# A change to a kernel

A Trainium2 kernel in Tile. Each change is traced through the code before it is run; then its result is given, and at the end why.

## The inputs

From the reference program:

~~~python
D_MODEL = 1024
BATCH = 1
SEQ = 512
DEPTH = 2
HEAD_DIM = 64
N_Q_HEADS = 8
N_KV_HEADS = 2
GQA_GROUP = N_Q_HEADS // N_KV_HEADS
WINDOW = 128
ROPE_THETA = 10000.0
RET_HEADS = 4
RET_QK_DIM = 128
RET_V_DIM = 2 * RET_QK_DIM
RET_CHUNK = 128
RET_THETA = 10000.0
D_FF = 4 * D_MODEL
EPS = 1e-6
ATT_Q = N_Q_HEADS * HEAD_DIM
ATT_KV = N_KV_HEADS * HEAD_DIM
RET_QK = RET_HEADS * RET_QK_DIM
RET_V = RET_HEADS * RET_V_DIM
SPLIT_SIZES = (ATT_Q, ATT_KV, ATT_KV, RET_QK, RET_QK, RET_V, RET_V, D_MODEL, D_MODEL)
W_IN = sum(SPLIT_SIZES)
SPLIT_POINTS = tuple(int(v) for v in np.cumsum(SPLIT_SIZES)[:-1])
GRID_W = 64
CTX_LEN = 256
D_MIX = D_MODEL
D_MLSTM = D_MIX // 2
D_NA = D_MIX - D_MLSTM
H_MLSTM = D_MLSTM // HEAD_DIM
H_NA = D_NA // HEAD_DIM
N_GATE = 4 * H_MLSTM
D_IN = 4 * D_MLSTM + 3 * D_NA + N_GATE
MLSTM_CHUNK = 64
NA_ROWS_MAX = 8
NA_COLS = 16
D_FF_2 = 4 * D_MODEL
N_MOD = 6
ROPE_BASE = 10000.0
F_BIAS_LO = 3.0
F_BIAS_HI = 6.0
_drawn_inputs = setup_inputs
def setup_inputs(seed=0):
    out = dict(first_inputs(seed))
    for name, value in second_inputs(seed + 1).items():
        if name != "x":
            out[name + "_2"] = value
    return out
def setup_inputs(seed=0):
    import zlib
    import numpy as np
    out = dict(_drawn_inputs(seed))
    spreads = {}
    factors = {'sinks': 6.938,
     'norm1_g_2': 5.777,
     'mlstm_norm_g_2': 8.0,
     'rpb_2': 8.0,
     'norm2_g_2': 4.381,
     'final_g_2': 2.844}
    for name, (base, spread) in spreads.items():
        noise = np.random.default_rng([zlib.crc32(name.encode()), seed]).standard_normal(out[name].shape)
        drawn = base * np.exp(spread * noise) if base else spread * noise
        out[name] = jnp.asarray(drawn.astype(out[name].dtype))
    for name, factor in factors.items():
        out[name] = (out[name] * factor).astype(out[name].dtype)
    return out
~~~

## The kernel

This version passes the check below. Parts that the changes do not touch are left out, as marked.

~~~python
import itertools
import numpy as np
import concourse.bass as bass
from concourse import mybir
F32 = mybir.dt.float32
F32R = mybir.dt.float32r
AF = mybir.ActivationFunctionType
ALU = mybir.AluOpType
AX = mybir.AxisListType
PSUM = bass.MemoryType.PSUM
NEG = -1.0e30
EPS = 1e-6
T = 512
D = 1024
KT = 8
# ... lines 16 to 74 left out
def woven(main, nmain, side, nside):
    j = 0
    for i, _ in enumerate(main):
# ... lines 78 to 86 left out
def run(*gens):
    for g in gens:
        for _ in g:
            pass
def mesh(*parts):
    order = sorted(((i + 0.5) / n, k) for k, (_, n) in enumerate(parts) for i in range(n))
    for _, k in order:
# ... lines 94 to 110 left out
class Net:
# ... lines 112 to 114 left out
        self.A = A
        self.out = out
        self.n = 0
    def nm(self, base):
        self.n += 1
        return f"{base}_{self.n}"
# ... lines 121 to 124 left out
    def t(self, pool, shape, dt=F32, tag=None, bufs=None):
        tag = tag or self.nm("t")
        kw = {} if bufs is None else {"bufs": bufs}
        return pool.tile(shape, dt, name=self.nm(tag), tag=tag, **kw)
    def u(self, n=T, dt=F32):
        return self.t(self.up, [128, T], dt, "u")[:, :n]
# ... lines 131 to 145 left out
    def split(self, src, n=T, into=None):
        nc = self.nc
        hi, lo = into or self.pair(n)
        nc.scalar.activation(hi, src, AF.Copy)
        nc.vector.tensor_tensor(lo, src, hi.bitcast(F32), op=ALU.subtract)
        return hi, lo
    def scaled_split(self, src, g):
        nc = self.nc
        hi, lo = self.pair(T)
        nc.scalar.activation(hi, src, AF.Copy, scale=g)
        nc.vector.scalar_tensor_tensor(lo, src, g, hi.bitcast(F32), op0=ALU.mult, op1=ALU.subtract)
        return hi, lo
    def w_load(self, ap, kt, cols):
        st = self.t(self.wp, [128, 2048], F32, "wst", 2)
        v = st[:, : kt * cols].rearrange("p (k c) -> p k c", k=kt)
        self.nc.sync.dma_start(out=v, in_=ap.rearrange("(k p) c -> p k c", p=128))
        return v
    def w_split(self, v, kt, cols):
# ... lines 164 to 168 left out
        nc.scalar.activation(h, v, AF.Copy)
        nc.vector.tensor_tensor(l, v, h.bitcast(F32), op=ALU.subtract)
        return h, l
    def w_tiles(self, ap, kt):
        C = ap.shape[1]
        per = 2048 // (kt * 128)
        for c0 in range(0, C, per * 128):
            n = min(per * 128, C - c0)
            v = self.w_load(ap[:, c0 : c0 + n], kt, n)
# ... lines 178 to 186 left out
        ps = self.ps("g")[:, :n]
# ... lines 188 to 191 left out
    def products(self, ap, xs, n, kt, sink, order=None, lead=False):
        tiles = enumerate(self.w_tiles(ap, kt) if hasattr(ap, "shape") else ap)
        if lead:
            (_, a), (_, b) = next(tiles), next(tiles)
            ps = [self.ps("g")[:, :n] for _ in range(2)]
# ... lines 197 to 208 left out
    def tok_products(self, ap, xs, nb, evac):
# ... lines 210 to 212 left out
        for k0 in range(0, KT, kper):
            v = self.w_load(ap[k0 * 128 : (k0 + kper) * 128, :], kper, cols)
            ws.append(self.w_split(v, kper, cols))
        mm = self.nc.tensor.matmul
        for b in range(nb):
            ps = self.ps("g")[:, :cols]
            bs = slice(b * 128, (b + 1) * 128)
            for k in range(KT):
# ... lines 221 to 224 left out
                mm(out=ps, lhsT=xs[k][1][:, bs], rhs=wh[:, kk], start=False, stop=k == KT - 1)
            evac(b, ps)
            yield
    def sq_acc(self, acc, src, first, n=T, eng=None):
        nc = self.nc
        if first:
            nc.scalar.activation(acc, src, AF.Square)
        else:
            s = self.u(n)
            nc.scalar.activation(s, src, AF.Square)
            (eng or nc.vector).tensor_tensor(acc, acc, s, op=ALU.add)
    def rstd_cols(self, col, v, n):
        nc = self.nc
        sh = list(col.shape)
        m, y, t = [self.t(self.sp, [128, 16], F32, f"rs{i}", 2)[:, : sh[1]] for i in range(3)]
        V = nc.vector
        I32 = mybir.dt.int32
        V.tensor_scalar(m, v, 1.0 / n, EPS, op0=ALU.mult, op1=ALU.add)
        V.tensor_scalar(y.bitcast(I32), m.bitcast(I32), -0.5, 1597463007.0, op0=ALU.mult, op1=ALU.add)
        for i in range(3):
            V.tensor_tensor(t, y, y, op=ALU.mult)
            V.scalar_tensor_tensor(t, t, -0.5, m, op0=ALU.mult, op1=ALU.mult)
            V.scalar_tensor_tensor(col if i == 2 else y, t, 1.5, y, op0=ALU.add, op1=ALU.mult)
    def tok_sums(self, ps, accs, nb):
        mm = self.nc.tensor.matmul
        for b in range(nb):
            for i, a in enumerate(accs):
                mm(out=ps[:, b : b + 1], lhsT=a[:, b * 128 : (b + 1) * 128], rhs=self.ones[:, 0:1],
                   start=i == 0, stop=i == len(accs) - 1)
    def bcast(self, ps, col, nb):
        for b in range(nb):
            self.nc.tensor.matmul(out=ps[:, b * 128 : (b + 1) * 128],
                                  lhsT=col[:, b : b + 1].broadcast_to([128, 128]),
                                  rhs=self.ident, start=True, stop=True)
    def rms_end(self, acc, square=False, n=T):
        nc = self.nc
        nb = n // 128
        ps = self.ps("t")
        self.tok_sums(ps, [acc], nb)
        col = self.t(self.sp, [128, 4], F32, "rc", 2)
        self.rstd_cols(col[:, 0:nb], ps[:, 0:nb], D)
        src = col
        if square:
            src = self.t(self.sp, [128, 4], F32, "rc2", 2)
# ... lines 269 to 274 left out
    def transposes(self, srcs, n):
        for k in range(KT):
# ... lines 277 to 281 left out
    def load_tokens(self, ap, n):
        srcs = [[self.u(), self.u()] for _ in range(n // 128)]
# ... lines 284 to 287 left out
    def get_x(self, d, n=T):
        src = self.packed(n)
        xs = []
        for k in range(KT):
# ... lines 292 to 294 left out
    def put_x(self, xs, d):
        for k in range(KT):
# ... lines 297 to 305 left out
    def rotate(self, ps, cos, sin, kind, scale=1.0):
        nc = self.nc
        z, zs = self.u(), self.u()
        nc.scalar.activation(z, ps, AF.Copy, scale=scale)
# ... lines 310 to 312 left out
        nc.vector.tensor_tensor(z, z, zs, op=ALU.add)
        return z
    def key_pairs(self, z, p0, n):
# ... lines 316 to 318 left out
        nc.scalar.activation(h2[0:64], src, AF.Copy)
        nc.scalar.activation(h2[64:128], src, AF.Copy)
# ... lines 321 to 324 left out
    def query_stack(self, z, p0, n, perm=None):
# ... lines 326 to 332 left out
        nc.scalar.activation(a, src, AF.Copy)
        nc.vector.tensor_tensor(b, src, a.bitcast(F32), op=ALU.subtract)
        return qs
    def consts(self):
        nc, A = self.nc, self.A
        cp = self.cp
        self.ident = self.t(cp, [128, 128])
        nc.sync.dma_start(out=self.ident, in_=A["c_id"])
        self.ones = self.t(cp, [128, 1])
        nc.gpsimd.memset(self.ones, 1.0)
    def attention(self, zq, zk, av, sink8, ao):
# ... lines 344 to 354 left out
        def scores(i):
# ... lines 356 to 359 left out
            k0 = (b + 1 - nb) * 128
            S = self.ps("s").rearrange("p (j k) -> p j k", j=2)
            mx, den, nm = [self.t(self.bp, [128, 2], F32, tag, 4) for tag in ("mx", "den", "nm")]
            ss = self.u().rearrange("p (j k) -> p j k", j=2)
            for j in range(2):
                lq = qs[p][j][:, b * 128 : (b + 1) * 128]
                mm(out=S[:, j, :nk], lhsT=lq, rhs=kh[:, k0 : k0 + nk], start=True, stop=False)
                mm(out=S[:, j, :nk], lhsT=lq, rhs=kl[:, k0 : k0 + nk], start=False, stop=True)
            s8 = sink8[:, 2 * p : 2 * p + 2]
            for j in range(2):
                V.tensor_tensor_reduce(ss[:, j, :nk], S[:, j, :nk], self.band[:, 256 - nk :], 1.0,
                                       s8[:, j : j + 1], ALU.add, ALU.max, mx[:, j : j + 1])
            V.tensor_scalar(nm, mx, -0.125, None, op0=ALU.mult)
            V.tensor_tensor(mx, s8, mx, op=ALU.subtract)
            for j in range(2):
                nc.scalar.activation(ss[:, j, :nk], ss[:, j, :nk], AF.Exp, bias=nm[:, j : j + 1], scale=0.125,
                                     accum_out=den[:, j : j + 1])
            nc.scalar.activation(mx, mx, AF.Exp, scale=0.125)
            V.tensor_tensor(den, den, mx, op=ALU.add)
            V.reciprocal(den, den)
            nc.scalar.activation(ss[:, 0, :nk], ss[:, 0, :nk], AF.Copy, scale=den[:, 0:1])
            V.tensor_scalar(ss[:, 1, :nk], ss[:, 1, :nk], den[:, 1:2], None, op0=ALU.mult)
            units[i] = (nb, k0, ss)
        def turn(i):
            nb, k0, ss = units[i]
            pt = self.ps("t")
            for c in range(nb):
                for j in range(2):
                    nc.tensor.transpose(pt[:, (2 * c + j) * 128 : (2 * c + j + 1) * 128],
                                        ss[:, j, c * 128 : (c + 1) * 128], self.ident)
            P = self.u()
            if i % 2 == 0:
                nc.scalar.activation(P[:, : 256 * nb], pt[:, : 256 * nb], AF.Copy)
            else:
                V.tensor_copy(P[:, : 256 * nb], pt[:, : 256 * nb])
            units[i] = (nb, k0, P)
        def values(i):
            p, b = divmod(i, 4)
            nb, k0, P = units.pop(i)
# ... lines 399 to 401 left out
            for c in range(nb):
                for j in range(2):
                    mm(out=outs[p][64 * j : 64 * j + 64, 128 * b : 128 * b + 128], lhsT=av[:, k0 // 128 + c, g : g + 64],
# ... lines 405 to 408 left out
    def retention(self, h, q, k, v, gate, rt):
# ... lines 410 to 421 left out
        for e in range(2):
# ... lines 423 to 427 left out
            nc.scalar.activation(r, ps, AF.Copy)
# ... lines 429 to 431 left out
            if e:
                nc.vector.tensor_tensor(s, s, sq[0], op=ALU.add)
            yield
        ps = self.ps("o")
        self.tok_sums(ps, sq[1:], 4)
        col = self.t(self.sp, [128, 4], F32, "rc", 2)
# ... lines 438 to 451 left out
        nc.vector.tensor_tensor(z, ps, row, op=ALU.mult)
# ... lines 453 to 458 left out
        nc.vector.tensor_tensor(z, ps, row, op=ALU.mult)
        nc.scalar.activation(z, z, AF.Sigmoid)
        return z
    def mlp(self, w1, w2, xs, n, done, parts=4):
        nc = self.nc
        F = FF // parts
        for q in range(parts):
# ... lines 466 to 471 left out
            yield from self.products(w1[:, q * F : (q + 1) * F], xs, n, KT, up)
            yield from self.products(w2[q * F : (q + 1) * F, :], us, n, F // 128, lambda m, ps: done(q, m, ps))
    def first_block(self):
        nc, A = self.nc, self.A
        with self.pool("b1") as self.bp:
            self.consts()
            gm = self.gm = self.t(self.cp, [128, 5, KT])
            rows = self.u()
            for i, (nm, l) in enumerate((("g_mix", 0), ("g_mix", 1), ("g_mlp", 0), ("g_mlp", 1), ("g_final", None))):
# ... lines 481 to 486 left out
            acc = self.u()
            tiles = self.w_tiles(A["w_in"][0][:, 0:640], KT)
            xs, hs = [], []
            def use(k):
                hs.append(self.scaled_split(xs[k], gm[:, 0, k : k + 1]))
                self.sq_acc(acc, xs[k], k == 0, eng=nc.gpsimd if k < KT - 2 else nc.vector)
# ... lines 493 to 499 left out
            use(KT - 1)
            self.band = self.t(self.bp, [128, 256])
            self.dec = self.t(self.bp, [128, 4, T])
            sink8 = self.t(self.bp, [128, 16])
            def later(l):
                nc.sync.dma_start(out=self.band, in_=A["c_band"])
                nc.sync.dma_start(out=sink8,
                                  in_=A["sinks"].rearrange("l h -> (l h)").unsqueeze(0).broadcast_to([128, 16]))
# ... lines 508 to 510 left out
            nx, acc, hs = self.hybrid(0, acc, hs, gm, sink8[:, 0:8], chain([first], tiles), later)
            xs, acc, hs = self.hybrid(1, acc, hs, gm, sink8[:, 8:16], self.w_tiles(A["w_in"][1][:, 0:640], KT), idle)
        return xs, acc
    def final_norm(self, xs, acc, hx):
        _, row = self.rms_end(acc)
        yield
        acc = self.u()
        for k in range(KT):
            self.nc.vector.scalar_tensor_tensor(xs[k], xs[k], self.gm[:, 4, k : k + 1], row, op0=ALU.mult, op1=ALU.mult)
            self.sq_acc(acc, xs[k], k == 0)
            yield
        yield from self.modulate(xs, acc, self.mods[0], 0, 0, T, hx)
        self.put_x(xs, self.xd)
    def hybrid(self, l, acc, hs, gm, sink8, tiles, later):
        nc, A = self.nc, self.A
        w_in = A["w_in"][l]
        col, row = self.rms_end(acc)
        rot = self.t(self.bp, [128, 4, T], F32, "rot", 1)
# ... lines 529 to 531 left out
        nc.gpsimd.tensor_tensor(rot[:, 2:4], rot[:, 2:4], row.unsqueeze(1).broadcast_to([128, 2, T]), op=ALU.mult)
        z = []
        run(self.products(tiles, hs, T, KT, lambda i, ps: z.append(self.rotate(ps, rot[:, 0], rot[:, 1], 0))))
        later(l)
        av = self.t(self.bp, [128, 4, 128], F32, "av", 1)
        run(self.tok_products(w_in[:, 640:768], hs, 4,
                              lambda b, ps: nc.scalar.activation(av[:, b], ps, AF.Copy, scale=col[:, b : b + 1])))
        qk, vs = [], []
        def projections():
            for h in range(4):
                for o in (768, 1280):
                    yield from self.products(
                        w_in[:, o + 128 * h : o + 128 * h + 128], hs, T, KT,
                        lambda i, ps: qk.append(self.split(self.rotate(ps, rot[:, 2], rot[:, 3], 1))))
                v = self.t(self.bp, [128, 4, 256], F32, "rv", 4)
                vs.append(v)
                yield from self.tok_products(
                    w_in[:, 1792 + 256 * h : 2048 + 256 * h], hs, 4,
                    lambda b, ps: nc.scalar.activation(v[:, b], ps, AF.Copy, scale=col[:, b : b + 1]))
        ao = []
        weave(projections(), 24, self.attention(z[:4], z[4], av, sink8, ao), 22)
        rt, gates, sg = [], [], []
        def ret_gates(h):
            return self.products(w_in[:, 2816 + 256 * h : 3072 + 256 * h], hs, T, KT,
                                 lambda i, ps: gates.append(self.silu_gate(ps, row)))
        def mix_gates(m):
            for o in (3840, 4864):
                yield from self.products(w_in[:, o + 128 * m : o + 128 * m + 256], hs, T, KT,
                                         lambda i, ps: sg.append(self.sig_gate(ps, row)))
# ... lines 561 to 567 left out
        for m in range(0, KT, 2):
            if m:
                run(mix_gates(m))
            g4 = sg[2 * m : 2 * m + 4]
            cs = slice(128 * m, 128 * m + 256)
            w4 = self.w_tiles(A["w_a"][l][:, cs], 4)
            w8 = self.w_tiles(A["w_b"][l][:, cs], KT)
            for j in range(2):
                pa = self.gemm_t(next(w4), ao, T, 4)
                nc.vector.tensor_tensor(g4[j], g4[j], pa, op=ALU.mult)
                pb = self.gemm_t(next(w8), rt, T, KT)
                nc.vector.tensor_tensor(g4[2 + j], g4[2 + j], pb, op=ALU.mult)
                nc.vector.tensor_tensor(g4[j], g4[j], g4[2 + j], op=ALU.add)
                into = None
                if m < 4:
                    two = self.t(self.bp, [128, 4, 256], F32, "rv", 4).bitcast(F32R)
                    into = [two[:, 2 * i : 2 * i + 2].rearrange("p b e -> p (b e)") for i in range(2)]
                mx.append(self.split(g4[j], into=into))
        xs = self.get_x(self.xd)
        acc = self.u()
        hs = []
        def add_mix(m, ps):
            nc.vector.tensor_tensor(xs[m], xs[m], ps, op=ALU.add)
            hs.append(self.scaled_split(xs[m], gm[:, 2 + l, m : m + 1]))
            self.sq_acc(acc, xs[m], m == 0)
        run(self.products(A["w_out"][l], mx, T, KT, add_mix))
        _, r2 = self.rms_end(acc, square=True)
        acc2 = self.u()
        nxt = []
        def done(q, m, ps):
            t = self.u()
            nc.vector.tensor_tensor(t, ps, r2, op=ALU.mult)
            nc.vector.tensor_tensor(xs[m], xs[m], t, op=ALU.add)
            if q == 3:
                if l == 0:
                    nxt.append(self.scaled_split(xs[m], gm[:, 1, m : m + 1]))
                self.sq_acc(acc2, xs[m], m == 0)
        side = self.modulation(l)
        if l == 1:
            side = chain(side, self.ctx_start())
        weave(self.mlp(A["w_up"][l], A["w_down"][l], hs, T, done), 56, side, 24 + 10 * l)
        if l == 0:
            self.put_x(xs, self.xd)
        return xs, acc2, nxt
    def token_major(self, xs, m):
        nc = self.nc
        x, y = self.u(), self.u()
        nc.scalar.activation(x, xs[m], AF.Copy, scale=self.vc[:, 1, 16 + m : 17 + m])
        ps = self.ps("s")
        for b in range(4):
            nc.tensor.transpose(ps[:, b * 128 : (b + 1) * 128], x[:, b * 128 : (b + 1) * 128], self.ident)
        nc.scalar.activation(y, ps, AF.Copy)
        return y.rearrange("p (b f) -> p b f", b=4)
    def store_y(self, ys, acc):
        nc = self.nc
        ps = self.ps("t")
        self.tok_sums(ps, [acc], 4)
        col = self.t(self.sp, [128, 4], F32, "rc", 2)
        self.rstd_cols(col, ps[:, 0:4], D)
        for m, y in enumerate(ys):
            if m % 4 == 3:
                nc.gpsimd.tensor_tensor(y, y, col.unsqueeze(2).broadcast_to([128, 4, 128]), op=ALU.mult)
            elif m % 4 == 1:
                for b in range(4):
                    nc.scalar.activation(y[:, b], y[:, b], AF.Copy, scale=col[:, b : b + 1])
            else:
                nc.vector.tensor_tensor(y, y, col.unsqueeze(2).broadcast_to([128, 4, 128]), op=ALU.mult)
            nc.sync.dma_start(out=self.out[0, :, m * 128 : (m + 1) * 128].rearrange("(b p) f -> p b f", p=128), in_=y)
    def vec_cols(self):
        nc, A = self.nc, self.A
        self.vc = self.t(self.cp, [128, 2, 128])
        rows = self.u()
        nc.gpsimd.memset(rows[:, 0:256], 0.0)
        dma = nc.sync.dma_start
        for l in range(2):
            dma(out=rows[48 * l : 48 * l + 48, 0:128], in_=A["b_ada_2"][l].rearrange("(m p) -> m p", p=128))
        for i, nm in enumerate(("norm1_g_2", "norm2_g_2")):
            dma(out=rows[96 + 16 * i : 112 + 16 * i, 0:128], in_=A[nm].rearrange("l (m p) -> (l m) p", p=128))
        dma(out=rows[0:8, 128:256], in_=A["c_2"][0].rearrange("(m p) -> m p", p=128))
        dma(out=rows[8:16, 128:256], in_=A["c_ctx_2"].rearrange("(m p) -> m p", p=128))
        dma(out=rows[16:24, 128:256], in_=A["final_g_2"].rearrange("(m p) -> m p", p=128))
        ps = self.ps("t")
# ... lines 650 to 693 stand in the diff
        sh = lambda k: mod[:, 24 * which + k, c : c + 1]
        sc = lambda k: mod[:, 24 * which + 8 + k, c : c + 1]
        if n != T:
            h = self.t(self.hp, [128, KT, 2, n], F32R, "hc", 1)
        ts = {}
        def scale(k):
            ts[k] = self.u(n)
            nc.scalar.activation(ts[k], xs[k], AF.Copy, scale=sc(k))
        def mult(k):
            (nc.gpsimd if k % 2 else nc.vector).tensor_tensor(ts[k], ts[k], row, op=ALU.mult)
        def parts(k):
            t = ts.pop(k)
            hi, lo = self.pair(n) if n == T else (h[:, k, 0], h[:, k, 1])
            nc.scalar.activation(hi, t, AF.Identity, bias=sh(k))
            nc.vector.scalar_tensor_tensor(lo, t, sh(k), hi.bitcast(F32), op0=ALU.add, op1=ALU.subtract)
            hs.append((hi, lo))
        yield from staged(KT, scale, mult, parts)
    def gate_weights(self, w_in, l):
        nc, A = self.nc, self.A
        raw = self.u(256).rearrange("p (k c) -> p k c", k=KT)
        nc.sync.dma_start(out=raw, in_=w_in[:, 3584:3616].rearrange("(k p) c -> p k c", p=128))
        st = self.t(self.wp, [128, 2048], F32, "wst", 2)[:, :1024].rearrange("p (k c) -> p k c", k=KT)
        nc.gpsimd.memset(st, 0.0)
        for i in range(4):
            nc.gpsimd.tensor_copy(st[:, :, 32 * i : 32 * i + 8], raw[:, :, 8 * i : 8 * i + 8])
        bias = self.t(self.bp, [128, 1], F32, "gb", 2)
        nc.gpsimd.memset(bias, 0.0)
        for i in range(4):
            nc.sync.dma_start(out=bias[32 * i : 32 * i + 8, :], in_=A["b_gate_2"][l, 8 * i : 8 * i + 8].unsqueeze(1),
                              allow_slow_non_contiguous=True)
        return self.w_split(st, KT, 128), bias
    def gate_rows(self, ps, bias, n, m0, res):
        nc = self.nc
        nch = n // 128
        V = nc.vector
        row = lambda: self.u(n)[0:64]
        ig = row()
        V.tensor_scalar(ig, ps[0:64], bias[0:64], None, op0=ALU.add)
        fz = row()
        V.tensor_scalar(fz, ps[64:128], bias[64:128], None, op0=ALU.add)
        yield
        e = row()
        nc.scalar.activation(e, fz, AF.Abs)
        nc.scalar.activation(e, e, AF.Exp, scale=-1.0)
        s = row()
        V.tensor_scalar(s, e, 2.0, None, op0=ALU.add)
        V.reciprocal(s, s)
        V.tensor_tensor(s, s, e, op=ALU.mult)
        V.tensor_tensor(e, s, s, op=ALU.mult)
        p = row()
        V.tensor_scalar(p, e, 1.0 / 15.0, None, op0=ALU.mult)
        yield
        for k in (13, 11, 9, 7, 5, 3):
            V.scalar_tensor_tensor(p, p, 1.0 / k, e, op0=ALU.add, op1=ALU.mult)
        V.scalar_tensor_tensor(p, p, 1.0, s, op0=ALU.add, op1=ALU.mult)
        V.tensor_scalar(fz, fz, 0.0, None, op0=ALU.min)
        V.scalar_tensor_tensor(fz, p, -2.0, fz, op0=ALU.mult, op1=ALU.add)
        yield
        m, b = row(), row()
        nc.gpsimd.memset(m, 0.0)
        nc.gpsimd.memset(b, 0.0)
        rst = row()
        nc.sync.dma_start(out=rst, in_=self.A["c_rst"][:, :n])
        fw, bw = slice(0, 8), slice(32, 40)
        i_fw = 0.0 if m0 is None else m0[fw]
        i_bw = 0.0 if m0 is None else m0[bw]
        V.tensor_tensor_scan(m[fw], fz[fw], ig[fw], i_fw, op0=ALU.add, op1=ALU.max)
        V.tensor_tensor_scan(m[bw, ::-1], fz[bw, ::-1], ig[bw, ::-1], i_bw, op0=ALU.add, op1=ALU.max)
        V.tensor_tensor_scan(b[fw], rst[fw], fz[fw], 0.0, op0=ALU.mult, op1=ALU.add)
        V.tensor_tensor_scan(b[bw, ::-1], rst[bw, ::-1], fz[bw, ::-1], 0.0, op0=ALU.mult, op1=ALU.add)
        yield
        a = row()
        V.tensor_tensor(a, b, m, op=ALU.subtract)
        e1 = self.u(n)
        e2 = self.u(n)
        V.tensor_tensor(e1[0:64], ig, b, op=ALU.subtract)
        pe = self.t(self.bp, [64, 2, 4], F32, "pe", 2)
        nc.gpsimd.memset(pe, 0.0)
        if m0 is not None:
            V.tensor_copy(pe[fw, 0, 0:1], m0[fw])
# ... lines 774 to 781 left out
        mb = lambda i: pe[:, i, 0:nch].unsqueeze(2).broadcast_to([64, nch, 128])
        tmp = row()
        V.tensor_tensor(g(tmp), g(a), mb(0), op=ALU.add)
        nc.scalar.activation(e1[64:128], tmp, AF.Exp)
        V.tensor_tensor(g(tmp), g(e1[0:64]), mb(1), op=ALU.add)
        nc.scalar.activation(e2[0:64], tmp, AF.Exp)
        nc.scalar.activation(e2[64:128], m, AF.Exp, scale=-1.0)
        we = self.t(self.bp, [64, 4], F32, "we", 2)
# ... lines 790 to 792 left out
        mend = self.t(self.bp, [64, 1], F32, "mend", 2)
# ... lines 794 to 801 left out
    def gate_cols(self, rows, n):
# ... lines 803 to 806 left out
        cols = self.t(self.bp, [128, 4, 4, 2, 8], F32, "gcols", 2)
        for c in range(nch):
            ps2 = self.ps("t")
            for i, e_ in enumerate((e1, e2)):
                nc.tensor.transpose(ps2[:, 128 * i : 128 * i + 128], e_[:, 128 * c : 128 * c + 128], self.ident)
            nc.scalar.activation(cols[:, c], ps2[:, :256].rearrange("p (q d h) -> p q d h", q=4, d=2)[:, :, :, 0:8], AF.Copy)
# ... lines 813 to 820 left out
        wc = self.t(self.bp, [128, 8, 4], F32, "wc", 2)
        V.tensor_copy(wc[:, :, 0:nch], psw[:, 0 : 8 * nch].rearrange("p (i c) -> p i c", c=nch))
        return dr, cols, wc, mend
    def states(self, s, n, C, st):
# ... lines 825 to 827 left out
        _, cols, wc, _ = s["gates"]
        nch = n // 128
        if st is not None:
            new = st["C"] = self.t(self.bp, [128, 4, 2, 65], F32, "C", 1)
        kt, vw = {}, {}
        rows = [(slice(64 * h, 64 * h + 64), slice(65 * h, 65 * h + 65)) for h in range(2)]
        def turn(p):
# ... lines 835 to 838 left out
            nc.scalar.activation(kt[p], ps[:, :n], AF.Copy)
            hs = slice(2 * p, 2 * p + 2)
            vw[p] = [self.t(self.bp, [128, 4, 2, 65], F32, "vw", 3) for _ in range(2)]
            for d in range(2):
                nc.gpsimd.tensor_tensor(vw[p][d][:, 0:nch], va[:, :, hs],
                                        cols[:, 0:nch, 2, d, hs].unsqueeze(3).broadcast_to([128, nch, 2, 65]), op=ALU.mult)
        def chain_(p):
            S = self.sb[p % 2]
            for d in range(2):
# ... lines 848 to 859 left out
                for i, c in enumerate(order if st is not None else order[:-1]):
                    for r, e in rows:
                        dst = S[r, d, order[i + 1], e] if i < nch - 1 else new[r, p, d]
                        V.scalar_tensor_tensor(dst, S[r, d, c, e], wc[r, 2 * p + d, c : c + 1], ps[r, 65 * c : 65 * c + 65],
                                               op0=ALU.mult, op1=ALU.add)
# ... lines 865 to 868 left out
    def mlstm(self, s, n, C, st, so, ys):
# ... lines 870 to 872 left out
        dr, cols, _, _ = s["gates"]
# ... lines 874 to 879 left out
        def weights(i):
# ... lines 881 to 883 left out
            for j in range(2):
                nc.sync.dma_start(out=W[:, j].rearrange("p c t -> p (c t)"),
                                  in_=dr[0, r + j : r + j + 1, 128 * c0 : 128 * c0 + 256].broadcast_to([128, 256]))
            wf = W.rearrange("p j c t -> p (j c) t")
            nc.gpsimd.tensor_tensor(wf, wf, self.tri[:, d].unsqueeze(1).broadcast_to([128, 4, 128]), op=ALU.add)
# ... lines 889 to 893 left out
        def prepare(i):
# ... lines 895 to 898 left out
            for e in range(2):
                wb = self.u(n)
                for h in range(2):
                    r = 32 * e + 2 * p + h
                    nc.sync.dma_start(out=wb[64 * h : 64 * h + 64], in_=dr[1, r : r + 1, :n].broadcast_to([64, n]))
# ... lines 904 to 906 left out
        def scores(i):
            p, c0, d = at(i)
            if d == 0:
                S = Ss[i] = [self.ps("s") for _ in range(2)]
# ... lines 911 to 919 left out
        def outs(i):
# ... lines 921 to 928 left out
            den = self.t(self.bp, [128, 2, 2], F32, "mden", 3)
# ... lines 930 to 932 left out
            rb = den.unsqueeze(3).broadcast_to([128, 2, 2, 64])
# ... lines 934 to 938 left out
            else:
                tv = self.u(256).rearrange("p (c j e) -> p c j e", j=2, e=64)
                V.tensor_tensor(tv, o[:, :, :, 0:64], rb, op=ALU.mult)
                nc.gpsimd.tensor_tensor(dst, dst, tv, op=ALU.add)
# ... lines 943 to 953 left out
    def head_norm(self, H, p, so, n):
# ... lines 955 to 959 left out
        wide = lambda ap: ap.unsqueeze(2).broadcast_to([128, nh, 64])
        mu, var, rs = [self.t(self.bp, [128, 8], F32, tag, 2)[:, :nh] for tag in ("mu", "var", "hrs")]
        V.tensor_reduce(mu, hv, axis=AX.X, op=ALU.add)
        V.tensor_scalar(mu, mu, -1.0 / 64, None, op0=ALU.mult)
        V.tensor_tensor(hv, hv, wide(mu), op=ALU.add)
        sq = self.u(n)
        nc.scalar.activation(sq, H, AF.Square)
        V.tensor_reduce(var, sq.rearrange("p (h e) -> p h e", e=64), axis=AX.X, op=ALU.add)
# ... lines 968 to 972 left out
    def out_gate(self, w, hs, n, l, so):
        nc = self.nc
        mg = self.u()
        nc.sync.dma_start(out=mg, in_=self.A["mlstm_norm_g_2"][l].unsqueeze(0).broadcast_to([128, T]))
        so += [self.u() for _ in range(n // 128)]
# ... lines 978 to 983 left out
    def proj(self, w, hs, n, res, scale=1.0):
        src = self.packed(n)
        def sink(i, ps):
            res.append(next(src))
            self.nc.scalar.activation(res[-1], ps, AF.Copy, scale=scale)
        return self.products(w, hs, n, KT, sink)
    def v_aug(self, w, hs, n, st):
        nc = self.nc
        nch = n // 128
        va = st["va"] = self.t(self.bp, [128, 4, 8, 65], F32, "va", 1)[:, :nch]
        nc.gpsimd.memset(va[:, :, :, 64:65], 1.0)
        for c0 in range(0, T, 256):
            yield from self.tok_products(
                w[:, c0 : c0 + 256], hs, nch,
                lambda b, ps: nc.scalar.activation(va[:, b, c0 // 64 : c0 // 64 + 4, 0:64],
                                                   ps.rearrange("p (h e) -> p h e", e=64), AF.Copy))
    def na_finish(self, po, n, perm, ys):
# ... lines 1001 to 1004 left out
        nc.scalar.activation(a, s, AF.Copy)
        nc.vector.tensor_tensor(b, s, a.bitcast(F32), op=ALU.subtract)
        ys.append((hi, lo))
    def na_scale(self, P, den, on_act):
        nc = self.nc
        nc.vector.reciprocal(den, den)
        if on_act:
            nc.scalar.activation(P, P, AF.Copy, scale=den)
        else:
            nc.vector.tensor_scalar(P, P, den, None, op0=ALU.mult)
    def na_ctx(self, zq, zk, vc, ys):
# ... lines 1016 to 1023 left out
        def scores(i):
# ... lines 1025 to 1030 left out
            mx, den = [self.t(self.bp, [128, 2], F32, tag, 4)[:, 0:1] for tag in ("nmx", "nden")]
            nc.vector.tensor_reduce(mx, S, axis=AX.X, op=ALU.max)
            nc.vector.tensor_scalar(mx, mx, -1.0, None, op0=ALU.mult)
            P = units[i] = self.u(256)
            nc.scalar.activation(P, S, AF.Exp, bias=mx, accum_out=den)
            self.na_scale(P, den, i % 2)
        def turn(i):
            P = units[i]
            pt = self.ps("t")
            for c in range(2):
                nc.tensor.transpose(pt[:, 128 * c : 128 * c + 128], P[:, 128 * c : 128 * c + 128], self.ident)
            PT = units[i] = self.u(256)
            nc.vector.tensor_copy(PT, pt[:, 0:256])
        def values(i):
# ... lines 1045 to 1051 left out
            for c in range(2):
                for j in range(2):
                    mm(out=outs[p][64 * j : 64 * j + 64, 128 * b : 128 * b + 128],
                       lhsT=vc[c][:, 128 * p + 64 * j : 128 * p + 64 * j + 64], rhs=PT[j][:, 128 * c : 128 * c + 128],
# ... lines 1056 to 1059 left out
    def bias_table(self, l, h):
        nc = self.nc
        raw = self.t(self.bp, [128, 8, 32], F32, "braw", 2)
# ... lines 1063 to 1067 left out
        tb = self.t(self.bp, [128, 768], F32, "btab", 2)
        rv = raw[:, ::-1, ::-1]
        o = 0
        for c0, w in ((16, 16), (8, 8), (8, 8), (0, 16), (16, 16), (0, 16), (8, 8), (16, 8)):
            d = lambda ap: ap[:, o : o + 8 * w].rearrange("p (r c) -> p r c", r=8)
            nc.gpsimd.tensor_tensor(d(tb), rv[:, :, c0 : c0 + w], d(self.win), op=ALU.add)
            o += 8 * w
        return tb
    def na_x(self, l, zq, zk, V, zkc, vc, ys):
# ... lines 1077 to 1098 left out
        def scores(i):
# ... lines 1100 to 1106 left out
            mx, den = [self.t(self.bp, [128, 2], F32, tag, 4) for tag in ("nmx", "nden")]
            c = 256
            for (n, hi), (_, lo) in zip(patch(kh, v0, v1), patch(kl, v0, v1)):
# ... lines 1110 to 1112 left out
            nc.vector.tensor_reduce(mx[:, 0:1], S[:, 0:256], axis=AX.X, op=ALU.max)
            nc.vector.tensor_tensor_reduce(S[:, 256:512], S[:, 256:512], tb[:, o : o + 256], 1.0, mx[:, 0:1],
                                           ALU.add, ALU.max, mx[:, 1:2])
            nc.vector.tensor_scalar(mx[:, 1:2], mx[:, 1:2], -1.0, None, op0=ALU.mult)
            P = units[i] = self.u()
            nc.scalar.activation(P, S, AF.Exp, bias=mx[:, 1:2], accum_out=den[:, 0:1])
            self.na_scale(P, den[:, 0:1], i % 2)
        def turn(i):
            P = units[i]
            pt = self.ps("t")
            for c in range(4):
                nc.tensor.transpose(pt[:, 128 * c : 128 * c + 128], P[:, 128 * c : 128 * c + 128], self.ident)
            PT = units[i] = self.u()
            nc.scalar.activation(PT[:, 0:224], pt[:, 0:224], AF.Copy)
            nc.vector.tensor_copy(PT[:, 224:512], pt[:, 224:512])
        def values(i):
# ... lines 1129 to 1135 left out
            _, v0, v1 = blocks[b]
            for c, v in enumerate((vc[0], vc[1], V[v0], V[v1])):
# ... lines 1138 to 1144 left out
    def na_values(self, w, hs, V, c0):
        nc = self.nc
        zs = []
        def sink(i, ps):
            z = self.u()
            g = ps.rearrange("p (r c) -> p r c", c=64)
            nc.scalar.activation(z[:, 0:384].rearrange("p (b r c) -> p r b c", b=3, r=8),
                                 g[:, :, 8:56].rearrange("p r (b c) -> p r b c", c=16), AF.Copy)
# ... lines 1153 to 1155 left out
        yield from self.products(w, hs, T, KT, sink)
        for b in range(0, 4, 2):
# ... lines 1158 to 1161 left out
            for i in range(2):
                nc.scalar.activation(V[b + i][:, c0 : c0 + 256], ps[:, 256 * i : 256 * i + 256], AF.Copy)
    def tok_values(self, w, hs, v):
        nc = self.nc
        v += [self.u() for _ in range(2)]
        for c0 in range(0, T, 256):
            yield from self.tok_products(w[:, c0 : c0 + 256], hs, 2,
                                         lambda b, ps: nc.scalar.activation(v[b][:, c0 : c0 + 256], ps, AF.Copy))
# ... lines 1170 to 1176 left out
    def gates(self, l, hs, n, m0):
        gw, bias = self.gate_weights(self.A["w_in_2"][l], l)
        rows = []
        steps = self.gate_rows(self.gemm_t(gw, hs, n, KT), bias, n, m0, rows)
# ... lines 1181 to 1192 left out
    def x_proj(self, l, hs, s, m0, so):
# ... lines 1194 to 1197 left out
        s["v"] = [self.u() for _ in range(4)]
# ... lines 1199 to 1207 left out
        turned = lambda c, nm, scale: self.products(
            w[:, c : c + 512], hs, T, KT, lambda i, ps: s[nm].append(self.rotate(ps, rope[0], rope[1], 0, scale)))
# ... lines 1210 to 1213 left out
    def mix_out(self, l, xs, ys, mod, c, n):
        V = self.nc.vector
        accs = []
        def add(m, ps):
            if m == 0:
                accs.append(self.u(n))
            acc = accs[0]
            V.scalar_tensor_tensor(xs[m], ps, mod[:, 16 + m, c : c + 1], xs[m], op0=ALU.mult, op1=ALU.add)
            self.sq_acc(acc, xs[m], m == 0, n)
        return accs, self.products(self.A["w_out_2"][l], ys, n, KT, add, [4, 5, 6, 7, 0, 1, 2, 3], True)
    def mlp2(self, l, xs, hs, mod, c, n, acc, parts, then=None):
        V = self.nc.vector
        def done(q, m, ps):
            V.scalar_tensor_tensor(xs[m], ps, mod[:, 40 + m, c : c + 1], xs[m], op0=ALU.mult, op1=ALU.add)
            if q == parts - 1:
                self.sq_acc(acc, xs[m], m == 0, n)
# ... lines 1230 to 1237 left out
        for k, ps in self.transposes(self.load_tokens(self.A["ctx_2"][0], 256), 256):
# ... lines 1239 to 1245 left out
    def second_block(self, xs, acc):
        C = 256
        with self.pool("b2") as self.bp:
            self.tri = self.const_load("c_tri", [128, 2, 128])
            self.win = self.const_load("c_win", [128, 768])
            self.sb = [self.t(self.bp, [128, 2, 4, 130]) for _ in range(2)]
# ... lines 1252 to 1255 left out
            sc, stc = {}, {}
# ... lines 1257 to 1259 left out
            mesh((self.ctx_na_proj(0, hc, sc), 12), (self.final_norm(xs, acc, hx), 20))
            na = self.na_ctx(sc["q"], sc["k"], sc["v"], ync)
            mesh((chain(self.ctx_ml_proj(0, hc, sc), self.out_gate(w[0], hc, C, 0, soc)), 17), (na, 20))
# ... lines 1263 to 1265 left out
            pr = self.x_proj(0, hx, sx, sc["gates"][3], so)
            mesh((pr, 12), (self.mlstm(sc, C, None, stc, soc, ymc), 16))
# ... lines 1268 to 1271 left out
            na = self.na_x(0, sx["q"], sx["k"], sx["v"], sc["k"], sc["v"], yn)
# ... lines 1273 to 1287 left out
            sc, stc, sx = {}, {}, {}
            ym, yn, so = [], [], []
            hx = []
            mesh((chain(self.ctx_na_proj(1, hc, sc, False), self.ctx_ml_proj(1, hc, sc, False)), 18),
                 (self.modulate(xs, xacc, mods[1], 0, 0, T, hx), 18))
            self.put_x(xs, self.xd)
            pr = self.x_proj(1, hx, sx, sc["gates"][3], so)
            mesh((pr, 9), (self.mlstm_states(sc, C, stc), 6))
            na = self.na_x(1, sx["q"], sx["k"], sx["v"], sc["k"], sc["v"], yn)
# ... lines 1297 to 1311 left out
    def mix_in(self, l, ys, before):
        xs = self.get_x(self.xd)
        acc, g = self.mix_out(l, xs, ys, self.mods[l], 0, T)
# ... lines 1315 to 1318 left out
        return xs, hx, self.modulate(xs, acc[0], self.mods[l], 1, 0, T, hx)
    def const_load(self, nm, sh):
        t = self.t(self.bp, sh)
        self.nc.sync.dma_start(out=t, in_=self.A[nm])
        return t
    def build(self):
        P = self.pool
        with P("cc") as self.cp, P("ww") as self.wp, P("hh") as self.hp, P("ss") as self.sp, P("uu", NU) as self.up, \
                P("dd", 1, bass.MemoryType.DRAM) as self.dp, \
                P("pg", 3, PSUM) as pg, P("ps", 2, PSUM) as ps, P("pt", 2, PSUM) as pt, P("po", 1, PSUM) as po:
            self.pp = {"g": pg, "s": ps, "t": pt, "o": po}
            self.xd = [self.t(self.dp, [128, T]) for _ in range(KT)]
            self.cd = [self.t(self.dp, [128, 256]) for _ in range(KT)]
# ... lines 1332 to 1349 left out
~~~

## The check

Each version is built for the chip and then run in the instruction-level simulator with its race detector on. The run must end, and the outputs must be finite and agree with the reference within bounds. A version can fail by a data race, a semaphore race, a deadlock, NaN or inf, wrong values, a read of memory that it has not written, or a refusal by the build. The simulator fills memory that was never written with NaN and refuses most reads of bytes that still belong to an earlier tile. Tile gives a tile its slot at its first write; tiles of one tag take their slots in the order in which the code first writes them, while other ready work may be reordered; a deadlock over slots is found when the kernel is built.

## Change 1, to the kernel above

~~~diff
--- before.py
+++ after.py
@@ -650,44 +650,58 @@
         for i in range(2):
             nc.tensor.transpose(ps[:, 128 * i : 128 * i + 128], rows[:, 128 * i : 128 * i + 128], self.ident)
         nc.vector.tensor_copy(self.vc, ps[:, 0:256].rearrange("p (i c) -> p i c", i=2))
-        self.silu_c = self.t(self.cp, [128, KT, 32])
-        nc.gpsimd.memset(self.silu_c, 0.0)
+        self.silu_c = self.t(self.cp, [128, 2, KT])
         sg = self.t(self.cp, [128, 16])
         nc.scalar.activation(sg, self.vc[:, 1, 0:16], AF.Sigmoid)
-        nc.vector.tensor_tensor(self.silu_c[:, :, 0:2].rearrange("p k c -> p c k"), sg.rearrange("p (c k) -> p c k", c=2),
-                                self.vc[:, 1, 0:16].rearrange("p (c k) -> p c k", c=2), op=ALU.mult)
+        nc.vector.tensor_tensor(self.silu_c.rearrange("p c k -> p (c k)"), sg, self.vc[:, 1, 0:16], op=ALU.mult)
+        self.pick = self.t(self.cp, [128, 2, 32])
+        nc.gpsimd.memset(self.pick, 0.0)
+        for c in range(2):
+            nc.gpsimd.memset(self.pick[:, c, c : c + 1], 1.0)
         self.mods = [self.t(self.cp, [128, 48, 2]) for _ in range(2)]
     def modulation(self, l):
         nc, A = self.nc, self.A
         if l == 0:
             self.vec_cols()
         mod = self.mods[l]
-        for i in range(12):
+        for q in range(3):
+            accs = [self.t(self.bp, [128, 4, 256], F32, "rv", 4).rearrange("p b e -> p (b e)").rearrange(
+                "p (c n) -> p c n", c=2) for _ in range(4)]
+            for j in range(4):
+                i = 4 * q + j
+                for k in range(KT):
+                    w = self.t(self.bp, [128, 512], F32, "ada", 2)
+                    nc.sync.dma_start(out=w, in_=A["w_ada_2"][l][k * 128 : k * 128 + 128, i * 512 : i * 512 + 512])
+                    for c, eng in enumerate((nc.gpsimd, nc.vector)):
+                        sc, acc = self.silu_c[:, c, k : k + 1], accs[j][:, c]
+                        if k == 0:
+                            eng.tensor_scalar(acc, w, sc, None, op0=ALU.mult)
+                        else:
+                            eng.scalar_tensor_tensor(acc, w, sc, acc, op0=ALU.mult, op1=ALU.add)
+                    if k % 4 == 3:
+                        yield
             ps = self.ps("s")
-            for k0 in range(0, KT, 4):
-                v = self.w_load(A["w_ada_2"][l][k0 * 128 : k0 * 128 + 512, i * 512 : i * 512 + 512], 4, 512)
+            for c in range(2):
                 for j in range(4):
-                    nc.tensor.matmul(out=ps[32 * j : 32 * j + 32, :], lhsT=self.silu_c[:, k0 + j, :], rhs=v[:, j],
-                                     start=k0 == 0, stop=k0 == 4)
-                if k0 == 0:
-                    yield
+                    nc.tensor.matmul(out=ps[32 * j : 32 * j + 32, :], lhsT=self.pick[:, c], rhs=accs[j][:, c],
+                                     start=c == 0, stop=c == 1)
             ev = self.u()
             nc.scalar.activation(ev, ps, AF.Copy)
             pt = self.ps("t")
             for m in range(4):
                 nc.tensor.transpose(pt[:, 128 * m : 128 * m + 128], ev[:, 128 * m : 128 * m + 128], self.ident)
-            red = self.t(self.sp, [128, 4, 2], F32, "red", 2)
-            nc.vector.tensor_reduce(red, pt.rearrange("p (m j c) -> p m c j", m=4, j=4)[:, :, 0:2, :], axis=AX.X, op=ALU.add)
-            nc.vector.tensor_tensor(mod[:, 4 * i : 4 * i + 4], red,
-                                    self.vc[:, 0, 48 * l + 4 * i : 48 * l + 4 * i + 4].unsqueeze(2).broadcast_to([128, 4, 2]),
-                                    op=ALU.add)
-            if i in (3, 9):
-                w = 0 if i == 3 else 1
+            o = 16 * q
+            nc.vector.tensor_tensor(
+                mod[:, o : o + 16].rearrange("p (j m) c -> p m j c", j=4),
+                pt.rearrange("p (m j c) -> p m j c", m=4, j=4)[:, :, :, 0:2],
+                self.vc[:, 0, 48 * l + o : 48 * l + o + 16].rearrange("p (j m) -> p m j", j=4).unsqueeze(3)
+                .broadcast_to([128, 4, 4, 2]), op=ALU.add)
+            if q != 1:
+                w = q // 2
                 sc = mod[:, 24 * w + 8 : 24 * w + 16, :]
                 o = 96 + 16 * w + 8 * l
                 nc.vector.scalar_tensor_tensor(sc, sc, 1.0, self.vc[:, 0, o : o + 8].unsqueeze(2).broadcast_to([128, 8, 2]),
                                                op0=ALU.add, op1=ALU.mult)
-            yield
     def modulate(self, xs, acc, mod, which, c, n, hs):
         nc = self.nc
         _, row = self.rms_end(acc, n=n)
~~~

### Trace

1. Hunks in order.
- `silu_c` goes from [128,8,32], zero-padded, to [128,2,8]; its memset goes; the multiply writes it flat.
- New `self.pick` [128,2,32] in `cp`, written by three GpSimd memsets.
- The loop of 12 becomes 3 groups `q` of 4 column blocks `j`; each group takes four tiles of tag "rv" (bufs 4) in `self.bp`, viewed [128,2,512].
- `w_load` (tag "wst") is replaced by `w` [128,512], new tag "ada", bufs 2, in `self.bp`, loaded on the sync queue.
- New multiply-accumulate over k: GpSimd for c=0, VectorE for c=1.
- PSUM "s" is taken after the loop; the matmuls use `pick` against `accs`.
- `tensor_reduce` and tag "red" go; one add writes 16 columns of `mod`.
- The scale step moves from i in (3, 9) to q in (0, 2); the trailing `yield` goes.

2. `silu_c`. `self.vc[:, 1, 0:16]` holds `c_2` in columns 0:8 and `c_ctx_2` in 8:16, from the DMAs into rows 0:8 and 8:16. The flat index (c k) gives c=0 columns 0..7 and c=1 columns 8..15, so `silu_c[p, c, k]` is silu of element 128k+p. All 16 columns are written before the first read, so the memset is not needed.

3. `pick`. The memset to 0.0 covers all 64 columns, then `pick[:, 0, 0]` and `pick[:, 1, 1]` become 1.0. These are overlapping writes on one tile, tracked by Tile, and each partition stays with the same core. `vec_cols` runs at l=0, before any matmul reads `pick`.

4. Yield count. `k % 4 == 3` fires at k=3 and 7: 2 × 4 × 3 = 24, as the old 12 × 2 and the `24 + 10 * l` passed to `weave`. The work after the last yield of q=2 (matmuls, add, scale) runs only if the generator is drained. The body of `weave` is left out. For l=1 `chain(side, self.ctx_start())` has to pass through that tail to reach `ctx_start`.

5. Can "rv" deadlock? The four slots held `vs[0..3]`, then the four `two` tiles (m=0 and m=2, two j each). `two` is read through `mx` by the `w_out` products, which `run` finishes in program order before `modulation` starts. `accs[0..3]` of q=0 take the four slots as those release. All four are live until the eight matmuls; q=1 waits on those only. The matmuls need an "s" tile, which the printed MLP lines never take. At l=1 the `v` tiles wait on the q=2 matmuls of l=0, which precede them. No cycle appears.

6. Accumulation by hand. q=0, j=0, k=0: rows 0:128, columns 0:512; `tensor_scalar` writes `accs[0][:, 0]` and `accs[0][:, 1]` in full, 512 columns each. k=1 reads and rewrites them. q=1, j=2, k=4: i=6, rows 512:640, columns 3072:3584. q=2, j=3, k=7: i=11, rows 896:1024, columns 5632:6144, the same end as the old code. The first access to each half is a write. "ada" alternates two slots, each released after both readers.

7. Space. "ada" adds 2 × 2048 = 4096 bytes per partition to pool "b1"; `cp` changes by −1024 + 64 + 256 = −704 bytes; "red" goes. The net growth is about 3.3 KiB in the first block. `NU` is left out, so the total cannot be formed.

8. PSUM accumulation. c=0 issues four `start=True` matmuls to partitions 0:32, 32:64, 64:96, 96:128 of one bank; c=1 adds to each. Does a later start clear an earlier group's bits? The Trainium skill, "PSUM — Partial Sum Buffer", states that the clear covers the bank on the written quadrants only, so these four groups are independent. Each output is 512 fp32, one bank. All are K=128 from partition 0, so one row tile with four column tiles. Row 32j+0 gets the partition sum of `accs[j][:, 0]` plus zero; row 32j+1 gets zero plus the sum of `accs[j][:, 1]`. All 128 partitions are written, so the copy to `ev` reads nothing unwritten.

9. Index map. `pt[p, 128m + 32j + c] = ev[32j + c, 128m + p]`, the result for output column 512(4q+j) + 128m + p. Its `mod` column is 16q + 4j + m, which `(j m)` at `o = 16 * q` gives. The bias view uses the same split at 48l + o; the largest index is 48+32+15 = 95. Shapes are [128,4,4,2] on all three operands, with one PSUM input.

10. Scale step. q=0, w=0: `mod[:, 8:16]`, inside 0:16, just written. q=2, w=1: `mod[:, 32:40]`, inside 32:48. The offsets 96+16w+8l are unchanged, and each scale is applied once.

11. Legality on GpSimd. For c=0 and k≥1 the code issues `nc.gpsimd.scalar_tensor_tensor(acc, w, sc, acc, ...)`, with two SBUF tensors and a pointer scalar. No operand is in PSUM. Every printed `scalar_tensor_tensor` of the passing kernel sits on VectorE; GpSimd carries only `memset`, `tensor_copy` and `tensor_tensor`. The removed lines and `mix_out` keep that pattern even where GpSimd shares work, as in `modulate`, whose `mult` alternates engines while `parts` does not. The Trainium skill, "VectorE: DVE Perf Modes", treats this instruction among the Vector instructions, and "GPSIMD Engine Reference" names `tensor_tensor`, `memset`, `tensor_copy`, `iota`, partition reductions and DMA, not this one. Whether GpSimd accepts it, the Trainium skill does not say outright. Nothing printed closes the suspicion, and the same holds more weakly for `tensor_scalar` with a pointer scalar at k=0.

12. "rv" aliasing and dtype. `accs` are plain F32 views and `pick` is F32, so the matmul operands agree. Each `accs` tile is a fresh allocation, and no handle to `two` or `v` is read after its slot passes on.

13. Neighbours. VectorE's chain on `accs[j][:, 1]` and GpSimd's on `accs[j][:, 0]` touch disjoint bytes; both only read `w`. All inputs start at partition 0, so the split-quadrant hang condition is not met. The shared port makes one engine block the other, which costs time only. The waits removed with "wst" and "red" guarded only those tiles. Arithmetic is fp32 throughout, so rounding stays comparable.

14. Weighing. Slots, indices, PSUM groups and first writes all close. Two places stay open, both met at the build: the three-operand instruction placed on GpSimd (step 11), reached at q=0, j=0, k=1 on every schedule, and the 4096 bytes of "ada" (step 7). The undrained tail of step 4 ranks lower, because it would be met only later, at run time. The forecast is a refusal by the build, most likely at `eng.scalar_tensor_tensor` with `eng` = `nc.gpsimd`; if both are accepted, the version should pass.

Verdict before the run: the build refuses it (chance of passing: 36 in 100).

### Result

The version was refused by the build.

~~~text
ValueError: I-3936: Engine Pool is invalid for TensorScalarPtr instruction. Must be DVE. A scalar_tensor_tensor runs only on the Vector engine (DVE), and the compiler refuses the program. Use nc.vector.scalar_tensor_tensor
  line 86, in weave: run(woven(main, nmain, side, nside))
  line 89, in run: for _ in g:
  line 80, in woven: if next(side, StopIteration) is StopIteration:
  line 680, in modulation: eng.scalar_tensor_tensor(acc, w, sc, acc, op0=ALU.mult, op1=ALU.add)
~~~

## Trying a fix

Step 11 found this fault. The message's Pool is `nc.gpsimd`, which `eng` holds for c=0, and line 680 is the `eng.scalar_tensor_tensor` first reached at q=0, j=0, k=1. A repair must form GpSimd's product and sum with `tensor_tensor`, which printed lines already run there.

~~~diff
--- before.py
+++ after.py
@@ -673,10 +673,13 @@
                     w = self.t(self.bp, [128, 512], F32, "ada", 2)
                     nc.sync.dma_start(out=w, in_=A["w_ada_2"][l][k * 128 : k * 128 + 128, i * 512 : i * 512 + 512])
-                    for c, eng in enumerate((nc.gpsimd, nc.vector)):
+                    for c, eng in ((1, nc.vector), (0, nc.gpsimd)):
                         sc, acc = self.silu_c[:, c, k : k + 1], accs[j][:, c]
                         if k == 0:
                             eng.tensor_scalar(acc, w, sc, None, op0=ALU.mult)
+                        elif c == 1:
+                            eng.scalar_tensor_tensor(acc, w, sc, acc, op0=ALU.mult, op1=ALU.add)
                         else:
-                            eng.scalar_tensor_tensor(acc, w, sc, acc, op0=ALU.mult, op1=ALU.add)
+                            eng.tensor_tensor(w, w, sc.broadcast_to([128, 512]), op=ALU.mult)
+                            eng.tensor_tensor(acc, acc, w, op=ALU.add)
                     if k % 4 == 3:
                         yield
~~~

VectorE reads `w` first, then GpSimd multiplies `w` in place and adds it to its own half; Tile orders the write after that read and the next load after both. No tile or yield is added. The `tensor_scalar` at k=0 came before line 680 without a refusal. Still open are the 4096 bytes of "ada" against an unprinted total and the work after the last yield, if `weave` leaves it undrained. A pass is more likely than not. Chance of passing: 73 in 100.

The patched version passed the check.

The run confirms that the build accepts the printed `tensor_tensor` pair on GpSimd and, in the passing build, `tensor_scalar` with a pointer scalar there; the patched version was not run on a chip. The patch cures the fault. It is not the only repair, so the word must before the patch is too strict: the message itself offers `nc.vector.scalar_tensor_tensor`, and the product could also be a `tensor_scalar` on GpSimd, a form that the build accepts at k=0. It gives up the two engines' free order on `w`: GpSimd's in-place multiply at k≥1 waits for VectorE's read. The space and drain doubts did not show in the check.

## Why change 1 failed

The deciding rule comes from the message: a `scalar_tensor_tensor` runs only on the Vector engine. Before the change nothing in `modulation` chose an engine through a variable, its sums over k were matmuls and a `tensor_reduce`, and every printed `scalar_tensor_tensor` of the passing kernel was on `nc.vector`.

On a chip. The build refuses this version, so no program exists and nothing reaches a chip.

The trace in hindsight. Step 11 decided it, naming the instruction and the engine; step 14 gave the trip. It rested on the usage pattern of the printed code, and the message supplies the rule. The patched version keeps "ada" with bufs 2, so the space doubt of step 7 closes. It keeps the same yields and the tail after the last one, so the doubt of step 4, which rested on the left-out body of `weave`, closes in the simulator. It also keeps the "rv", `pick` and index lines of steps 5, 8 and 9. The weaker doubt of step 11 closes too: `tensor_scalar` with a pointer scalar stays on GpSimd at k=0, and that version builds and passes.

To carry over. When a change picks the engine through a variable such as `eng`, check every instruction issued through it against each engine it can name; `scalar_tensor_tensor` is accepted only on `nc.vector`.
